# A change to a kernel

A Trainium2 kernel in raw Bass. Each change is traced through the code before it is run; then its result is given, and at the end why.

## The inputs

From the reference program:

~~~python
D_MODEL = 1024
BATCH = 1
SEQ = 256
DEPTH = 2
MEM_LEN = 256
POOL_WIDTH = D_MODEL // 2
POOL_GROUPS = 4
POOL_WINDOWS = (2, 4, 8, 16)
POOL_GROUP_IN = POOL_WIDTH // POOL_GROUPS
POOL_GROUP_OUT = D_MODEL // POOL_GROUPS
CONV_WIDTH = D_MODEL // 2
CONV_KERNEL = 31
IN_COLS = POOL_WIDTH + 2 * CONV_WIDTH + 2 * D_MODEL
N_XHEADS = 4
XHEAD_DIM = D_MODEL // N_XHEADS
D_FF = 2816
N_EXPERTS = 8
TOP_K = 2
N_DENSE = (DEPTH + 1) // 2
N_MOE = DEPTH // 2
EPS = 1e-6
kernel_name = "hybrid_pool_conformer_xattn_moe_trunk"
_drawn_inputs = setup_inputs
def setup_inputs(seed: int = 0) -> dict:
    key = jax.random.key(seed)
    ks = iter(jax.random.split(key, 32))
    f32 = jnp.float32
    def w(shape, fan_in):
        return jax.random.normal(next(ks), shape, f32) * (fan_in ** -0.5)
    def gain(shape):
        return 1.0 + 0.01 * jax.random.normal(next(ks), shape, f32)
    def bias(shape):
        return 0.01 * jax.random.normal(next(ks), shape, f32)
    return {
        "x": jax.random.normal(next(ks), (BATCH, SEQ, D_MODEL), f32),
        "mem": jax.random.normal(next(ks), (BATCH, MEM_LEN, D_MODEL), f32),
        "g_mix": gain((DEPTH, D_MODEL)),
        "w_in": w((DEPTH, D_MODEL, IN_COLS), D_MODEL),
        "w_pool": w((DEPTH, POOL_GROUPS, POOL_GROUP_IN, POOL_GROUP_OUT), POOL_GROUP_IN),
        "pool_scale": 1.0 + 0.02 * jax.random.normal(next(ks), (DEPTH, D_MODEL), f32),
        "w_dw": w((DEPTH, CONV_KERNEL, 1, CONV_WIDTH), CONV_KERNEL),
        "b_dw": bias((DEPTH, CONV_WIDTH)),
        "conv_ln_g": gain((DEPTH, CONV_WIDTH)),
        "conv_ln_b": bias((DEPTH, CONV_WIDTH)),
        "w_conv_out": w((DEPTH, CONV_WIDTH, D_MODEL), CONV_WIDTH),
        "w_mix_out": w((DEPTH, D_MODEL, D_MODEL), D_MODEL),
        "g_xattn": gain((DEPTH, D_MODEL)),
        "g_mem": gain((DEPTH, D_MODEL)),
        "w_xq": w((DEPTH, D_MODEL, D_MODEL), D_MODEL),
        "w_xkv": w((DEPTH, D_MODEL, 2 * D_MODEL), D_MODEL),
        "w_xo": w((DEPTH, D_MODEL, D_MODEL), D_MODEL),
        "g_ffn": gain((DEPTH, D_MODEL)),
        "w_ffn_gu": w((N_DENSE, D_MODEL, 2 * D_FF), D_MODEL),
        "w_ffn_down": w((N_DENSE, D_FF, D_MODEL), D_FF),
        "w_router": w((N_MOE, D_MODEL, N_EXPERTS), D_MODEL),
        "b_router": bias((N_MOE, N_EXPERTS)),
        "w_moe_gu": w((N_MOE, N_EXPERTS, D_MODEL, 2 * D_FF), D_MODEL),
        "w_moe_down": w((N_MOE, N_EXPERTS, D_FF, D_MODEL), D_FF),
        "g_final": gain((D_MODEL,)),
    }
def setup_inputs(seed=0):
    import zlib
    import numpy as np
    out = dict(_drawn_inputs(seed))
    spreads = {}
    factors = {'g_mix': 3.067,
     'conv_ln_g': 6.317,
     'conv_ln_b': 4.026,
     'g_xattn': 8.0,
     'g_mem': 8.0,
     'g_final': 185.002,
     'g_ffn': 8.0,
     'b_router': 64.0}
    for name, (base, spread) in spreads.items():
        noise = np.random.default_rng([zlib.crc32(name.encode()), seed]).standard_normal(out[name].shape)
        drawn = base * np.exp(spread * noise) if base else spread * noise
        out[name] = jnp.asarray(drawn.astype(out[name].dtype))
    for name, factor in factors.items():
        out[name] = (out[name] * factor).astype(out[name].dtype)
    return out
~~~

## The kernel

This version passes the check below. Parts that the changes do not touch are left out, as marked.

~~~python
import math
from contextlib import ExitStack
import concourse.bass as bass
from concourse import mybir
F32 = mybir.dt.float32
F32R = mybir.dt.float32r
I32 = mybir.dt.int32
ALU = mybir.AluOpType
ACT = mybir.ActivationFunctionType
X_AXIS = mybir.AxisListType.X
P = 128
EPS = 1e-6
UNIT = 2048
# ... lines 14 to 19 stand in the diff
        self.of = {}
        self.before = {}
        self.last = [None] * 8
    def add(self, label, bank):
        self.used[bank] += 1
        assert label not in self.of, label
        self.of[label] = (bank, self.used[bank])
        self.before[label], self.last[bank] = self.last[bank], label
def stream_plan(depth, n_blocks):
    units = []
    for L in range(depth):
# ... lines 31 to 45 left out
def ffn_units(L, n_blocks):
    units = []
# ... lines 48 to 52 left out
def expert_units(blocks):
# ... lines 54 to 57 left out
    units = []
# ... lines 59 to 63 left out
def trunk(nc, x, mem, g_mix, w_in, w_pool, pool_scale, w_dw, b_dw, conv_ln_g, conv_ln_b, w_conv_out,
          w_mix_out, g_xattn, g_mem, w_xq, w_xkv, w_xo, g_ffn, w_ffn_gu, w_ffn_down, w_router,
          b_router, w_moe_gu, w_moe_down, g_final, out):
    DEPTH, D = g_mix.shape
    S = x.shape[1]
    KC = D // P
    NT = S // P
    CW = w_dw.shape[3]
    CC = CW // P
    TAPS = w_dw.shape[1]
# ... lines 74 to 80 left out
    NB = FF // FB
    NE = w_moe_gu.shape[1]
    VROWS = 4 * DEPTH * KC + DEPTH * KC + 3 * DEPTH * CC
    assert (D, S, CW, DEPTH, NE) == (1024, 256, 512, 2, 8) and NB * FB == FF and VROWS <= P
    units = stream_plan(DEPTH, NB)
    NA = len(units)
    index = {u: n for n, u in enumerate(units)}
    MW = [1024, 1024, 512, 256]
    MB = len(MW)
# ... lines 90 to 92 left out
    MP = len(PIECES)
    piece = {bh: n for n, bh in enumerate(PIECES)}
    before_block = [sum(c < b for c, h in PIECES) for b in range(MB)]
    moe = expert_units(MW)
# ... lines 97 to 103 stand in the diff
        for b in pieces:
            plan.add(("norm", norm_id(kind, L), b), at[b])
    V_BANK, COUT_BANK, MIX_BANK = (6, 0), 2, (6, 4)
    plan_norm("mix", 0)
    for (kind, L, j) in units:
        if kind in ("a", "b"):
            plan.add((kind, L, j), 2 * j + (kind == "b"))
        elif kind == "pin":
            plan.add((kind, L, j), j)
        elif kind == "gate":
            plan.add((kind, L, j), (2 + j) % 4)
        elif kind == "wpool":
            for b in range(4):
                plan.add((kind, L, b), (6, 7, 4, 5)[b])
# ... lines 118 to 122 left out
        elif kind in ("mix", "xo") and j % 2 == 0:
# ... lines 124 to 139 left out
        if (kind, j) in (("mix", 2), ("q", 0)):
# ... lines 141 to 143 left out
        if (kind, L, j) in (("xo", 1, 3), ("gu", 0, 0)):
# ... lines 145 to 192 left out
    with ExitStack() as ctx:
        def sb(name, shape, dt=F32):
            return ctx.enter_context(nc.sbuf_tensor(name, shape, dt))
        def sem(name):
            return ctx.enter_context(nc.semaphore(name))
        bank = [ctx.enter_context(nc.psum_tensor(f"bank{b}", [P, 512], F32)) for b in range(8)]
        bank_full = [sem(f"bank_full{b}") for b in range(8)]
        arena = sb("arena", [P, RING_M * UNIT])
        raw = [arena[:, s * UNIT:(s + 1) * UNIT] for s in range(RING_M)]
# ... lines 202 to 217 left out
        mem_in = mem_b.rearrange("p (t d) -> p t d", t=NT)
# ... lines 219 to 228 left out
        rows = gate_b[:, 0:3 * P].rearrange("p (r n) -> p r n", r=3)
        WH = sb("WH", [P, HL, UNIT], F32R)
        WL = sb("WL", [P, HL, UNIT], F32R)
        xs = sb("xs", [P, NT, D])
        xn = sb("xn", [P, NT, D])
# ... lines 234 to 249 left out
        hTh, hTl, fin_gain = share([("hTh", [P, 2, S], F32R), ("hTl", [P, 2, S], F32R)],
                                   [("fin_gain", [P, KC, P], F32)])
        XH = sb("XH", [P, KC, S], F32R)
        XL = sb("XL", [P, KC, S], F32R)
# ... lines 254 to 267 left out
        ident = sb("ident", [P, P])
        upper = sb("upper", [P, P])
        ones = sb("ones", [P, P])
        iota = sb("iota", [P, P])
        vec = sb("vec", [P, VROWS + DEPTH * TAPS * CC])
        icnt = sb("icnt", [P, CC, PPAD])
        m16 = sb("m16", [P, CC, PPAD])
        ss = sb("ss", [P, 8, NT, 2])
        mhalf = sb("mhalf", [P, NT])
        vv = sb("vv", [P, 8, NT])
        rs = sb("rs", [P, 8, NT])
# ... lines 279 to 281 left out
        brow = sb("brow", [1, NE])
        bias = sb("bias", [P, NE])
        lgT = PM[0:NE, :, :].rearrange("p a b -> p (a b)")
        rq = sb("rq", [P, NT])
        unused = sb("unused", [P, 4])
# ... lines 287 to 308 left out
        def gcol(kind, L, c):
            return vec[:, GC[kind] + L * KC + c:GC[kind] + L * KC + c + 1]
# ... lines 311 to 315 left out
        raw_landed = [sem(f"raw_landed{s}") for s in range(RING_M)]
        hi_ready, lo_ready, unit_used = sem("hi_ready"), sem("lo_ready"), sem("unit_used")
        x_in = [sem(f"x_in{t}") for t in range(NT)]
        mem_in_s, rows_in, router_in, grow_in, gfin_in = (sem(n) for n in (
            "mem_landed", "rows_in", "router_in", "grow_in", "gfin_in"))
        c_id0, c_id, c_one, c_iota, c_cnt0, c_cnt, c_pad, vec_ready = (sem(n) for n in (
# ... lines 322 to 324 left out
        sq_done, var_ready, rstd_ready, xn_ready, ht_hi, ht_lo = (sem(n) for n in (
# ... lines 326 to 328 left out
        pool_step, pooled_hi, pooled_lo, zp_ready, conv_step = (sem(n) for n in (
            "pool_step", "pooled_hi", "pooled_lo", "zpool_ready", "conv_step"))
        cen_ready, csq_ready, cvar, cstd, crstd, cnorm, csilu, s_hi, s_lo = (sem(n) for n in (
            "conv_centred", "conv_squared", "conv_var", "conv_std", "conv_rstd", "conv_normed", "conv_silu",
            "s_hi", "s_lo"))
        zc_ready, z_ready, z_hi, z_lo, x_add, kT_ready, v_ready, qT_ready = (sem(n) for n in (
            "zc_ready", "z_ready", "z_hi", "z_lo", "x_add", "kT_ready", "v_ready", "qT_ready"))
        mx_ready, nmx_ready, p_exp, rden, p_norm, pT_ready, o_hi, o_lo = (sem(n) for n in (
            "mx_ready", "nmx_ready", "p_exp", "rden", "p_norm", "pT_ready", "o_hi", "o_lo"))
        silu_done, h_ready, hT_hi, hT_lo = (sem(n) for n in ("silu_done", "h_ready", "hT_hi", "hT_lo"))
        tab_ready, xnh_ready, xnl_ready, wr_hi, wr_lo, route, ex_ready, sel_ready = (sem(n) for n in (
            "table_ready", "xnh_ready", "xnl_ready", "wr_hi", "wr_lo", "route", "ex_ready", "sel_ready"))
        zero_ready, rq_ready, lgT_ready = sem("zero_ready"), sem("rq_ready"), sem("lgT_ready")
        zeros_set, xrows_zero, ebase_set, dispatch, xrows_out, xg_in, gate_pair = (sem(n) for n in (
            "zeros_set", "xrows_zeroed", "expert_bases", "dispatch", "rows_dispatched", "rows_loaded",
            "gate_pair"))
        y_out, y_stored, early_go, early_in, early_add = (sem(n) for n in (
            "y_evicted", "y_stored", "early_go", "early_in", "early_added"))
# ... lines 347 to 352 stand in the diff
        POOL_STEPS = 2 + 5 * CC
        def full(label):
            b, k = plan.of[label]
            return bank_full[b], k
# ... lines 357 to 364 left out
        def bk(label):
            return bank[plan.of[label][0]]
# ... lines 367 to 407 left out
        xn_b = xn[:, :, :].rearrange("p t d -> p (t d)")
        s1 = xn_b[:, 0:W1].rearrange("p (c s) -> p c s", c=CC)
        s2 = xn_b[:, W1:W1 + W2].rearrange("p (c s) -> p c s", c=CC - 1)
        XN = {("mix", 0): 0, ("mem", 0): 1, ("mix", 1): 2, ("ffn", 1): 3}
        def xadd(L, stage, i):
# ... lines 413 to 420 stand in the diff
            if kind == "logitsT":
                return lgT_ready, 1
            if kind in ("logits", "rank", "count", "gather"):
                return {"logits": (sel_ready, 4),
# ... lines 425 to 457 left out
        def wsrc(kind, L, j):
            if kind in ("a", "b", "pin", "gate"):
                c0 = {"pin": 0, "a": CW, "b": 2 * CW, "gate": 3 * CW}[kind] + j * 256
                return w_in[L].rearrange("(k p) n -> p k n", p=P)[:, :, c0:c0 + 256]
            if kind in ("k", "q"):
                w = w_xkv if kind == "k" else w_xq
                return w[L].rearrange("(k p) n -> p k n", p=P)[:, :, j * 256:j * 256 + 256]
            if kind == "wpool":
                return w_pool[L].rearrange("g p n -> p g n")
            if kind == "cout":
                return w_conv_out[L].rearrange("(k p) n -> p k n", p=P)[:, :, j * 512:j * 512 + 512]
            if kind in ("mix", "xo", "v"):
                w = {"mix": w_mix_out, "xo": w_xo, "v": w_xkv}[kind]
                c0 = (D if kind == "v" else 0) + (j // 2) * 512
                return w[L].rearrange("(k p) n -> p k n", p=P)[:, 4 * (j % 2):4 * (j % 2) + 4, c0:c0 + 512]
            if kind == "gu":
                return gu_src(w_ffn_gu[L // 2], j)
            return w_ffn_down[L // 2].rearrange("(b k p) n -> b p k n", k=2, p=P)[j]
# ... lines 476 to 478 left out
        def wdst(kind, slot):
            r = raw[slot]
            if kind in ("a", "b", "pin", "gate", "k", "q"):
                return r.rearrange("p (k n) -> p k n", k=8)
            if kind == "wpool":
                return r[:, 0:1024].rearrange("p (g n) -> p g n", g=4)
            if kind == "gu":
                return r.rearrange("p (k s f) -> p k s f", k=4, s=2)
            if kind == "down":
                return r.rearrange("p (k n) -> p k n", k=2)
            return r.rearrange("p (k n) -> p k n", k=4)
        def gathered(b):
            return bank[GATHER_BANK[b]][:, :].rearrange("p (c s) -> p c s", c=2)[:, :, 0:P]
        def rows_T(b):
            return bank[ROWS_BANK[b]][:, :].rearrange("p (c s) -> p c s", c=4)
        def width(n):
            return 1024 if n < NA and units[n][0] == "wpool" else UNIT
        block = ctx.enter_context(nc.Block())
        @block.sync
# ... lines 498 to 513 stand in the diff
                if kind == "gu":
                    for s in range(2):
                        sp.dma_start(dst[:, :, s, :], src[:, :, s, :]).then_inc(raw_landed[n % RING_A], 16)
                else:
                    sp.dma_start(dst, src).then_inc(raw_landed[n % RING_A], 16)
            def load_expert_unit(e, i):
                kind, b, q = moe[i]
                s = i % RING_M
                if kind == "down":
                    w = w_moe_down[0].rearrange("e (b k p) n -> e b p k n", k=2, p=P)
                    src = w[bass.ds(e, 1), F0[b] // 256 + q].rearrange("o p k n -> (o p) k n")
                    sp.dma_start(wdst("down", s), src).then_inc(raw_landed[s], 16)
# ... lines 526 to 528 left out
                if kind == "gu":
                    ks = KC * 128 // fw
                    dst = raw[s].rearrange("p (k s f) -> p k s f", s=2, f=fw)
                    for h in range(2):
                        src = w[bass.ds(e, 1), :, ks * q:ks * q + ks, h, f0:f0 + fw].rearrange("o p k f -> (o p) k f")
                        sp.dma_start(dst[:, :, h, :], src).then_inc(raw_landed[s], 16)
                else:
                    h = 0 if kind == "g" else 1
                    src = w[bass.ds(e, 1), :, 2 * q:2 * q + 2, h, f0:f0 + fw].rearrange("o p k f -> (o p) k f")
# ... lines 538 to 552 left out
            for i in range(RING_M, NM):
                sp.wait_ge(lo_ready, NA + i - RING_M + 1)
                load_expert_unit(0, i)
                if i == 22:
                    sp.wait_ge(xrows_out, 2 * NT * 16)
                    sp.wait_ge(g_lo, 4)
                    sp.dma_start(xg, xblock[1]).then_inc(xg_in, 16)
            sp.wait_ge(nit_ready, 1)
            n = sp.value_load(n_it[0:1, 0:1], min_val=NE - 1, max_val=2 * NE - 1)
            with sp.Fori(1, n) as it:
                for i in range(NM):
                    sp.wait_ge(lo_ready, upto(it, NM, NA + i - RING_M + 1))
# ... lines 565 to 568 left out
                        load_rows(it + 1, it)
            for i in range(NM):
                sp.wait_ge(lo_ready, upto(n, NM, NA + i - RING_M + 1))
                load_expert_unit(NE - 1, i)
                if i == 13:
# ... lines 574 to 583 stand in the diff
        dense_landed = []
        for n, (kind, L, j) in enumerate(units):
            landed[n % RING_A] += LANDS.get(kind, 16)
            dense_landed.append(landed[n % RING_A])
        landed_base = list(landed)
        moe_landed, per_slot = [], [0] * RING_M
        for i, (kind, b, q) in enumerate(moe):
# ... lines 591 to 593 left out
        def _(pool):
            g = nc.gpsimd
            g.memset(ident[:, :], 0.0).then_inc(c_id0, 1)
            g.memset(upper[:, :], 1.0).then_inc(c_id0, 1)
            g.memset(ones[:, :], 1.0).then_inc(c_one, 1)
# ... lines 599 to 702 left out
            last = NE - 1
# ... lines 704 to 721 left out
        def _(act):
            a = nc.scalar
            def hi(n):
                if n >= NA:
                    i = n - NA
                    act.wait_ge(raw_landed[i % RING_M], landed_base[i % RING_M] + moe_landed[i])
                else:
                    act.wait_ge(raw_landed[n % RING_A], dense_landed[n])
                if n >= HL:
                    act.wait_ge(*through(n - HL))
                s = raw[n % RING_A] if n < NA else raw[(n - NA) % RING_M]
                a.activation(WH[:, n % HL, 0:width(n)], s[:, 0:width(n)], ACT.Copy).then_inc(hi_ready, 1)
            def squares(N, src, pieces, ready):
                for i, (m, t) in enumerate(pieces):
                    act.wait_ge(*ready(i, t))
                    ms = slice(m * 512, m * 512 + 512)
                    a.activation(xn[:, t, ms], src[:, t, ms], ACT.Square, scale=D ** -0.5,
                                 accum_out=ss[:, N, t, m:m + 1]).then_inc(sq_done, 1)
            BY_HALF = [(m, t) for m in range(2) for t in range(NT)]
            BY_TILE = [(m, t) for t in range(NT) for m in range(2)]
            def norm_hi(kind, L, pieces=range(4)):
                N = norm_id(kind, L)
                for b in pieces:
                    act.wait_ge(*full(("norm", N, b)))
                    ps = bk(("norm", N, b))[:, :].rearrange("p (c s) -> p c s", c=2)
                    for c in range(2):
                        ins = a.activation(XH[:, 2 * b + c, :], ps[:, c, :], ACT.Copy,
                                           scale=gcol(kind, L, 2 * b + c))
                    ins.then_inc(ht_hi, 1)
            def x_squares(kind, L, stage, m):
                squares(norm_id(kind, L), xs, BY_HALF[2 * m:2 * m + 2],
                        lambda i, t: (x_add, xadd(L, stage, 2 * m + i)))
            def v_copies(L, m):
                for t in range(NT):
                    act.wait_ge(*full(("v", L, m, t)))
                    a.activation(v_sb[:, t, m * 512:m * 512 + 512], bk(("v", L, m, t))[:, :],
                                 ACT.Copy).then_inc(v_ready, 1)
# ... lines 759 to 770 stand in the diff
                if n < NA - 1 and (kind, j) != ("cout", 1):
                    hi(n + 2)
                if (kind, L, j) == ("a", 0, 0):
                    squares(norm_id("mem", 0), mem_in, BY_TILE, lambda i, t: (mem_in_s, 16))
# ... lines 775 to 779 left out
                if kind == "b":
                    if L or j:
                        act.wait_ge(cu_ready, 2 * L + j)
                    act.wait_ge(*full(("b", L, j)))
                    a.activation(sg, bk(("b", L, j))[:, :].rearrange("p (c s) -> p c s", c=2),
                                 ACT.Sigmoid).then_inc(sig_b, 1)
                if kind == "pin":
                    act.wait_ge(*full(("pin", L, j)))
                    if L:
                        act.wait_ge(s_lo, CC * L)
                    a.activation(pu[:, 2 * j:2 * j + 2, PPAD:PPAD + S],
                                 bk(("pin", L, j))[:, :].rearrange("p (c s) -> p c s", c=2),
                                 ACT.Copy).then_inc(pu_ready, 1)
                if kind == "gate":
                    act.wait_ge(*full(("gate", L, j)))
                    a.activation(gates[:, 2 * j:2 * j + 2, :],
                                 bk(("gate", L, j))[:, :].rearrange("p (c s) -> p c s", c=2),
# ... lines 797 to 802 stand in the diff
                                     scale=gcol("mem", ML, c)).then_inc(mT_hi, 1)
                if kind == "k":
                    act.wait_ge(*full(("k", L, j)))
                    a.activation(kT[:, 2 * j:2 * j + 2, :],
                                 bk(("k", L, j))[:, :].rearrange("p (c s) -> p c s", c=2),
                                 ACT.Copy).then_inc(kT_ready, 1)
                    if (L, j) == (1, 0):
                        norm_hi("mix", 1)
                if (kind, j) == ("v", 0):
                    act.wait_ge(cen_ready, L + 1)
                    a.activation(sqc, acc, ACT.Square).then_inc(csq_ready, 1)
                    a.activation(unused[:, 2 * L:2 * L + 1], ones[:, 0:1], ACT.Sqrt)
                if kind == "v" and j == 1:
# ... lines 816 to 822 left out
                    for c in range(CC):
                        act.wait_ge(cnorm, CC * L + c + 1)
                        a.activation(sgc[:, c, :], acc[:, c, :], ACT.Silu, bias=col(LB0, L, CC, c),
                                     scale=col(LG0, L, CC, c)).then_inc(csilu, 1)
# ... lines 827 to 852 left out
                if (kind, j) == ("q", 3):
                    act.wait_ge(rq_ready, L + 1)
                    for b in range(4):
                        act.wait_ge(nmx_ready, 4 * L + b + 1)
                        for h in range(2):
                            i = 2 * b + h
                            a.activation(prob[:, i, :], bk(("score", L, b))[:, h * S:h * S + S], ACT.Exp,
                                         bias=smx[:, 1, i:i + 1], scale=rq[:, b // 2:b // 2 + 1],
                                         accum_out=smx[:, 2, i:i + 1]).then_inc(p_exp, 1)
# ... lines 862 to 918 left out
            def turn_scalar(turn, last):
# ... lines 920 to 941 left out
                for i, (kind, b, q) in enumerate(moe):
# ... lines 943 to 960 left out
                    if (kind, b) == ("down", MB - 1):
                        act.wait_ge(y_stored, upto(turn, 16, 16))
                        for m in range(2):
                            act.wait_ge(*mfull(("y", m), turn))
                            if last:
                                a.activation(yh[:, m, :], bank[3 + m][:, :], ACT.Copy).then_inc(y_hi, 1)
                            else:
                                a.activation(ysb[:, m * 512:m * 512 + 512], bank[3 + m][:, :],
                                             ACT.Copy).then_inc(y_out, 1)
            with act.Fori(0, n) as it:
                act.wait_ge(tab_ready, it + 1)
                a.activation(cnts[:, 3:4], cnts[:, 2:3], ACT.Silu).then_inc(tab_ready, 1)
                turn_scalar(it, False)
# ... lines 974 to 986 stand in the diff
            dve.wait_ge(c_cnt0, 1 + CC)
            v.reciprocal(icnt[:, :, :], m16[:, :, :]).then_inc(c_cnt, 1)
            def lo(n):
                dve.wait_ge(hi_ready, n + 1)
                s = raw[n % RING_A] if n < NA else raw[(n - NA) % RING_M]
                w = width(n)
                v.tensor_tensor(WL[:, n % HL, 0:w], s[:, 0:w], WH[:, n % HL, 0:w].bitcast(F32),
                                ALU.subtract).then_inc(lo_ready, 1)
            def norm_var(N):
                dve.wait_ge(sq_done, 4 * N + 4)
                v.scalar_tensor_tensor(vv[:, N, :], ss[:, N, :, 0], EPS, ss[:, N, :, 1], ALU.add,
                                       ALU.add).then_inc(var_ready, 1)
            def norm_scale(N, src):
                norm_var(N)
                dve.wait_ge(rstd_ready, N + 1)
                for t in range(NT):
                    v.tensor_scalar(xn[:, t], src[:, t], rs[:, N, t:t + 1], None, ALU.mult).then_inc(xn_ready, 1)
            def norm_lo(kind, L, pieces=range(4)):
                N = norm_id(kind, L)
                for b in pieces:
                    dve.wait_ge(ht_hi, 4 * N + b + 1)
                    ps = bk(("norm", N, b))[:, :].rearrange("p (c s) -> p c s", c=2)
                    for c in range(2):
                        k = 2 * b + c
                        ins = v.scalar_tensor_tensor(XL[:, k, :], ps[:, c, :], gcol(kind, L, k),
                                                     XH[:, k, :].bitcast(F32), ALU.mult, ALU.subtract)
                    ins.then_inc(ht_lo, 1)
            conv_n = [0]
            def conv_taps(L, count):
                for _ in range(count):
# ... lines 1017 to 1022 left out
                    if k == 0:
                        if c % 2 == 0:
                            dve.wait_ge(cu_ready, 2 * L + half + 1)
                        v.tensor_scalar(acc[:, c, :], cu[:, c, 0:S], tap(L, 0, c), col(BD0, L, CC, c),
                                        ALU.mult, ALU.add).then_inc(conv_step, 1)
                    else:
                        dve.wait_ge(conv_step, conv_n[0] - 1)
                        v.scalar_tensor_tensor(acc[:, c, :], cu[:, c, k:k + S], tap(L, k, c), acc[:, c, :],
                                               ALU.mult, ALU.add).then_inc(conv_step, 1)
                    conv_n[0] += 1
            def add_x(L, stage, kind, halves):
                for m in halves:
                    for t in range(NT):
                        label = (kind, L, m, t)
# ... lines 1037 to 1062 stand in the diff
                    conv_taps(L, 5)
                if (kind, j) == ("a", 1):
                    conv_taps(L, 7)
                if kind == "pin":
                    conv_taps(L, 4 if (L, j) == (0, 0) else 8)
                if kind == "gate":
                    conv_taps(L, 8)
                if (kind, L, j) in (("pin", 0, 0), ("gu", 0, 5)):
                    ML = 0 if kind == "pin" else 1
                    for c in range(KC):
                        dve.wait_ge(mT_hi, 8 * ML + c + 1)
                        v.scalar_tensor_tensor(mTl[:, c, :], memT[:, c, :], gcol("mem", ML, c),
                                               mTh[:, c, :].bitcast(F32), ALU.mult,
                                               ALU.subtract).then_inc(mT_lo, 1)
                if kind == "wpool":
                    for b in range(4):
                        dve.wait_ge(*full(("wpool", L, b)))
# ... lines 1080 to 1133 left out
                if (kind, j) == ("q", 1):
                    N = norm_id("xattn", L)
# ... lines 1136 to 1280 left out
            def turn_vector(turn, last):
# ... lines 1282 to 1303 left out
                def add_early(p):
                    j, m = divmod(p, 2)
                    t = j % NT
                    ms = slice(m * 512, m * 512 + 512)
                    if p == 0:
                        dve.wait_ge(early_in, 2 * NT * 16)
                    if j >= NT:
                        dve.wait_ge(early_add, p - 2 * NT + 1)
                    v.scalar_tensor_tensor(xs[:, t, ms], early[j][:, ms], early_gate[:, j:j + 1], xs[:, t, ms],
                                           ALU.mult, ALU.add).then_inc(early_add, 1)
                for i, (kind, b, q) in enumerate(moe):
# ... lines 1315 to 1329 left out
                    if (kind, b, q) == ("down", MB - 2, 1) and not last:
                        rows_lo(1)
                    if last and (kind, b, q) == ("u", 0, 0):
                        v.tensor_copy(cur[:, 0, :], slotT[:, :, bass.ds(n, 1)].rearrange("p t o -> p (t o)")
                                      ).then_inc(cur_ready, 1)
                        dve.wait_ge(cur_ready, 1)
# ... lines 1336 to 1343 stand in the diff
                            v.tensor_tensor(yl[:, m, :], bank[3 + m][:, :], yh[:, m, :].bitcast(F32),
                                            ALU.subtract).then_inc(y_lo, 1)
            with dve.Fori(0, n) as it:
                turn_vector(it, False)
# ... lines 1348 to 1350 left out
            for r in range(4):
                m, t = divmod(r, 2)
                dve.wait_ge(*scattered(r, n))
                xv = xs[:, t, m * 512:m * 512 + 512]
                v.scalar_tensor_tensor(xv, bank[SC_BANK[r]][:, :], cur[:, 1, t:t + 1], xv,
# ... lines 1356 to 1373 stand in the diff
            def claim(label):
                if plan.before[label]:
                    pe.wait_ge(*read(plan.before[label]))
                return bank[plan.of[label][0]]
            def done(ins, label):
                ins.then_inc(bank_full[plan.of[label][0]], 1)
            def mm3(out, ah, al, bh, bl, start, stop, shared=False):
                te.matmul(out, ah, bh, start=start, stop=False, skip_group_check=shared)
                te.matmul(out, ah, bl, start=False, stop=False, skip_group_check=shared)
                return te.matmul(out, al, bh, start=False, stop=stop, skip_group_check=shared)
            def split(n):
                pe.wait_ge(lo_ready, n + 1)
                return WH[:, n % HL, :], WL[:, n % HL, :]
            def to_feature_major(kind, L, src, ready, pieces=range(4)):
                for b in pieces:
                    label = ("norm", norm_id(kind, L), b)
                    ps = claim(label)
                    for c in range(2):
                        for t in range(NT):
                            pe.wait_ge(*ready(t))
                            k = 2 * b + c
                            ins = te.transpose(ps[:, c * S + t * P:c * S + t * P + P],
                                               src[:, t, k * P:k * P + P], ident[:, :])
                    done(ins, label)
            def norm_T(kind, L):
                to_feature_major(kind, L, xn, lambda t: (xn_ready, 2 * XN[kind, L] + t + 1))
            def x_T(kind, L, stage, m):
                N, pieces = norm_id(kind, L), (2 * m, 2 * m + 1)
                ps = {b: claim(("norm", N, b)) for b in pieces}
                for t in range(NT):
                    pe.wait_ge(x_add, xadd(L, stage, 2 * m + t))
                    for b in pieces:
                        for c in range(2):
                            k = 2 * b + c
                            ins = te.transpose(ps[b][:, c * S + t * P:c * S + t * P + P],
                                               xs[:, t, k * P:k * P + P], ident[:, :])
                        if t == NT - 1:
# ... lines 1411 to 1424 stand in the diff
                wl = wl.rearrange("p (k n) -> p k n", k=k_chunks)
                for ct in range(cols // P):
                    if ct % 2 == 0:
                        lab = label(ct // 2)
                        ps = claim(lab)
                    o = ps[:, (ct % 2) * S:(ct % 2) * S + S]
                    cs = slice(ct * P, ct * P + P)
                    for k in range(k_chunks):
                        if ready and ct == 0:
                            pe.wait_ge(*ready(k))
                        ins = mm3(o, wh[:, k, cs], wl[:, k, cs], right_h[:, k, :], right_l[:, k, :],
# ... lines 1436 to 1441 stand in the diff
                wl = wl.rearrange("p (k n) -> p k n", k=KC)
                ps = claim(("q", L, j)) if (c, chunks[0]) == (0, 0) else bk(("q", L, j))
                for k in chunks:
                    if (j, c) == (0, 0):
                        pe.wait_ge(ht_lo, 4 * norm_id("xattn", L) + k // 2 + 1)
                    ins = mm3(ps[:, c * S:c * S + S], wh[:, k, c * P:c * P + P], wl[:, k, c * P:c * P + P],
                              XH[:, k, :], XL[:, k, :], k == 0 and (j > 1 or c == 0),
# ... lines 1449 to 1451 left out
            def token_major(n, kind, L, j, left_h, left_l, ready=None):
                wh, wl = split(n)
                wh = wh.rearrange("p (k n) -> p k n", k=4)
                wl = wl.rearrange("p (k n) -> p k n", k=4)
                m, kh = divmod(j, 2)
                for t in range(NT):
# ... lines 1458 to 1460 left out
                    for k in range(4):
                        kk = 4 * kh + k
                        if ready and t == 0:
                            pe.wait_ge(*ready(kk))
                        ins = mm3(ps[:, :], left_h[:, kk, ts], left_l[:, kk, ts], wh[:, k, :], wl[:, k, :],
                                  kk == 0, kk == KC - 1)
                    if kh == 1:
                        done(ins, label)
# ... lines 1469 to 1475 stand in the diff
                        norm_T("mem", 0)
                elif kind == "wpool":
                    pe.wait_ge(pooled_lo, 2 * L + 2)
                    wh, wl = split(n)
                    for b in range(4):
                        ps = claim((kind, L, b))
                        for c in range(2):
                            cs = slice(b * 256 + c * P, b * 256 + c * P + P)
# ... lines 1484 to 1532 left out
                elif kind == "gu":
                    b = j // 2
                    wh, wl = split(n)
                    wh = wh.rearrange("p (k n) -> p k n", k=4)
                    wl = wl.rearrange("p (k n) -> p k n", k=4)
                    for t in range(NT):
# ... lines 1539 to 1541 left out
                        for k in range(4):
                            kk = 4 * (j % 2) + k
# ... lines 1544 to 1787 left out
~~~

## The check

Each version is built for the chip and then run in the instruction-level simulator with its race detector on. The run must end, and the outputs must be finite and agree with the reference within bounds. A version can fail by a data race, a semaphore race, a deadlock, NaN or inf, wrong values, a read of memory that it has not written, or a refusal by the build. The simulator fills memory that was never written with NaN and refuses most reads of bytes that still belong to an earlier tile.

## Change 1, to the kernel above

~~~diff
--- before.py
+++ after.py
@@ -14,6 +14,8 @@
 RING_A = 4
 RING_M = 11
 HL = 3
+EARLY_AT = (13, 14, 17, 18, 21, 22, 25, 26)
+WARM_UP = (14, 4)
 class BankPlan:
     def __init__(self):
         self.used = [0] * 8
@@ -97,7 +99,8 @@
     NM = len(moe)
     assert NM % RING_M == 0 and NM % HL == 0
     plan = BankPlan()
-    plan.add(("vec",), 0)
+    plan.add(("vec",), 3)
+    plan.add(("vec2",), 3)
     def norm_id(kind, L):
         return {"mix": (0, 4), "mem": (1, 1), "xattn": (2, 5), "ffn": (3, 6), "final": (7, 7)}[kind][L]
     def plan_norm(kind, L, at=(4, 5, 6, 7), pieces=range(4)):
@@ -347,6 +350,8 @@
         nit_ready, cur_ready, PM_ready, PMr_ready, PT_ready, g_hi, g_lo, y_hi, y_lo, out_ready, stored = (
             sem(n) for n in ("nit_ready", "cur_ready", "PM_ready", "PMr_ready", "PT_ready", "gather_hi",
                              "gather_lo", "y_hi", "y_lo", "out_ready", "stored"))
+        first_half, hi_half, lo_half, gmix_in, x1_scaled, even_hi, even_lo = (sem(n) for n in (
+            "first_half", "hi_half", "lo_half", "gmix_in", "x1_scaled", "even_hi", "even_lo"))
         gained, out_scaled = sem("gained"), sem("out_scaled")
         ROUTE_DIFF, ROUTE_RANK, ROUTE_COUNT = 10, 13, 16
         DISPATCH_STEPS = 20
@@ -413,8 +418,8 @@
             return 12 * L + {"mix": 0, "xo": 4, "ffn": 8}[stage] + i + 1
         def read(label):
             kind, *r = label
-            if kind == "vec":
-                return vec_ready, 1
+            if kind in ("vec", "vec2"):
+                return vec_ready, 1 if kind == "vec" else 4
             if kind == "norm":
                 N, b = r
                 return (ht_hi if N == norm_id("mem", 0) else ht_lo), 4 * N + b + 1
@@ -498,16 +503,21 @@
         def _(sp):
             for t in range(NT):
                 sp.dma_start(xs[:, t, :], x[0].rearrange("(t p) d -> p t d", p=P)[:, t]).then_inc(x_in[t], 16)
-            sp.dma_start(wdst("a", 0), wsrc(*units[0])).then_inc(raw_landed[0], 16)
-            r = 0
-            for src in (g_mix, g_xattn, g_mem, g_ffn, pool_scale, b_dw, conv_ln_g, conv_ln_b):
+            sp.dma_start(rows[0:DEPTH * KC, 0, :], g_mix.rearrange("l (k p) -> (l k) p", p=P)).then_inc(gmix_in, 16)
+            sp.dma_start(wdst("a", 0)[:, 0:4], wsrc(*units[0])[:, 0:4]).then_inc(first_half, 16)
+            sp.dma_start(wdst("a", 0)[:, 4:8], wsrc(*units[0])[:, 4:8]).then_inc(raw_landed[0], 16)
+            sp.dma_start(wdst("b", 1), wsrc(*units[1])).then_inc(raw_landed[1], 16)
+            r = DEPTH * KC
+            for src in (g_xattn, g_mem, g_ffn, pool_scale, b_dw, conv_ln_g, conv_ln_b):
                 v = src.rearrange("l (k p) -> (l k) p", p=P)
                 sp.dma_start(rows[r:r + v.shape[0], 0, :], v).then_inc(rows_in, 16)
                 r += v.shape[0]
             sp.dma_start(rows[0:TAPS * CC, 1:1 + DEPTH, :],
                          w_dw.rearrange("l k o (c p) -> (k o c) l p", p=P)).then_inc(rows_in, 16)
             sp.dma_start(brow[:, :], b_router).then_inc(rows_in, 16)
-            for n, (kind, L, j) in list(enumerate(units))[1:]:
+            for n, (kind, L, j) in list(enumerate(units))[2:]:
+                if n == 3:
+                    sp.dma_start(mem_in, mem[0].rearrange("(t p) d -> p t d", p=P)).then_inc(mem_in_s, 16)
                 if n >= RING_A:
                     sp.wait_ge(lo_ready, n - RING_A + 1)
                 dst, src = wdst(kind, n % RING_A), wsrc(kind, L, j)
@@ -574,10 +584,11 @@
                     store_y(n - 1, n)
             sp.dma_start(fin_gain[:, :, :], g_final.rearrange("(o k p) -> o k p", o=1, p=P).to_broadcast([P, KC, P])
                          ).then_inc(gfin_in, 16)
-            for m in range(2):
-                sp.wait_ge(out_ready, m + 1)
-                sp.dma_start(out[0].rearrange("(t p) d -> p t d", p=P)[:, 1, m * 512:m * 512 + 512],
-                             xn[:, 1, m * 512:m * 512 + 512]).then_inc(stored, 16)
+            for r in range(1, 4):
+                m, t = divmod(r, 2)
+                sp.wait_ge(out_ready, r)
+                sp.dma_start(out[0].rearrange("(t p) d -> p t d", p=P)[:, t, m * 512:m * 512 + 512],
+                             xn[:, t, m * 512:m * 512 + 512]).then_inc(stored, 16)
             sp.wait_ge(stored, 4 * 16)
         LANDS = {"gu": 32}
         landed = [0] * RING_M
@@ -759,12 +770,24 @@
             def copy_hi(out, in_, full_label, s):
                 act.wait_ge(*full(full_label))
                 a.activation(out, in_, ACT.Copy).then_inc(s, 1)
-            squares(norm_id("mix", 0), xs, BY_TILE, lambda i, t: (x_in[t], 16))
-            hi(0)
-            act.dma_start(mem_in, mem[0].rearrange("(t p) d -> p t d", p=P)).then_inc(mem_in_s, 16)
+            act.wait_ge(c_one, 1)
+            a.activation(unused[:, 0:1], ones[:, 0:1], ACT.Square)
+            act.wait_ge(x_in[0], 16)
+            a.activation(xn[:, 0, :], xs[:, 0, :], ACT.Square, scale=D ** -0.5,
+                         accum_out=ss[:, 0, 0, 0:1]).then_inc(sq_done, 2)
+            act.wait_ge(first_half, 16)
+            a.activation(WH[:, 0, 0:1024], raw[0][:, 0:1024], ACT.Copy).then_inc(hi_half, 1)
+            act.wait_ge(rstd_ready, 1)
+            a.activation(xn[:, 1, :], xs[:, 1, :], ACT.Copy, scale=rs[:, 0, 1:2]).then_inc(x1_scaled, 1)
             act.wait_ge(vec_ready, 1)
-            act.wait_ge(c_one, 1)
-            norm_hi("mix", 0)
+            for b in range(4):
+                act.wait_ge(*full(("norm", 0, b)))
+                for c in range(2):
+                    a.activation(XH[:, 2 * b + c, :], bk(("norm", 0, b))[:, c * S:c * S + S], ACT.Copy,
+                                 scale=gcol("mix", 0, 2 * b + c)).then_inc(ht_hi if c else even_hi, 1)
+                if b == 1:
+                    act.wait_ge(raw_landed[0], 16)
+                    a.activation(WH[:, 0, 1024:2048], raw[0][:, 1024:2048], ACT.Copy).then_inc(hi_ready, 1)
             act.dma_start(wr[:, :, :], w_router[0].rearrange("(k p) e -> p k e", p=P)).then_inc(router_in, 16)
             hi(1)
             for n, (kind, L, j) in enumerate(units):
@@ -797,6 +820,7 @@
                                  ACT.Sigmoid).then_inc(gate_ready, 1)
                 if (kind, L, j) in (("b", 0, 1), ("gu", 0, 5)):
                     ML = 0 if kind == "b" else 1
+                    act.wait_ge(vec_ready, 4)
                     act.wait_ge(ht_hi, 4 * norm_id("mem", 0) + 4)
                     for c in range(KC):
                         a.activation(mTh[:, c, :], memT[:, c, :], ACT.Copy,
@@ -974,13 +998,12 @@
             turn_scalar(n, True)
             squares(norm_id("final", 0), xs, BY_HALF, lambda i, t: (x_add, xadd(1, "ffn", i)))
             act.wait_ge(rstd_ready, norm_id("final", 0) + 1)
-            for m in range(2):
-                ms = slice(m * 512, m * 512 + 512)
-                act.wait_ge(gained, 2 * m + 1)
-                a.activation(xn[:, 0, ms], xs[:, 0, ms], ACT.Copy, scale=rs[:, norm_id("final", 0), 0:1]
-                             ).then_inc(out_scaled, 1)
-                act.wait_ge(out_scaled, m + 1)
-                act.dma_start(out[0].rearrange("(t p) d -> p t d", p=P)[:, 0, ms], xn[:, 0, ms]).then_inc(stored, 16)
+            ms = slice(0, 512)
+            act.wait_ge(gained, 1)
+            a.activation(xn[:, 0, ms], xs[:, 0, ms], ACT.Copy, scale=rs[:, norm_id("final", 0), 0:1]
+                         ).then_inc(out_scaled, 1)
+            act.wait_ge(out_scaled, 1)
+            act.dma_start(out[0].rearrange("(t p) d -> p t d", p=P)[:, 0, ms], xn[:, 0, ms]).then_inc(stored, 16)
         @block.vector
         def _(dve):
             v = nc.vector
@@ -1037,26 +1060,47 @@
                         dve.wait_ge(*full(label))
                         v.tensor_tensor(xs[:, t, m * 512:m * 512 + 512], xs[:, t, m * 512:m * 512 + 512],
                                         bk(label)[:, :], ALU.add).then_inc(x_add, 1)
-            norm_scale(norm_id("mix", 0), xs)
-            lo(0)
+            dve.wait_ge(x_in[1], 16)
+            v.scalar_tensor_tensor(xn[:, 1, :], xs[:, 1, :], 1.0 / D, xs[:, 1, :], ALU.mult, ALU.mult,
+                                   accum_out=ss[:, 0, 1, 0:1]).then_inc(sq_done, 2)
+            dve.wait_ge(sq_done, 4)
+            v.tensor_scalar(vv[:, 0, :], ss[:, 0, :, 0], EPS, None, ALU.add).then_inc(var_ready, 1)
             dve.wait_ge(*full(("vec",)))
-            v.tensor_copy(vec[:, 0:VROWS], bank[0][:, 0:VROWS]).then_inc(c_cnt, 1)
-            v.tensor_copy(bias[:, :], bank[0][:, 504:504 + NE]).then_inc(c_cnt, 1)
-            v.tensor_copy(vec[:, VROWS:], bank[0][:, P:P + DEPTH * TAPS * CC]).then_inc(vec_ready, 1)
+            v.tensor_copy(vec[:, 0:DEPTH * KC], bank[3][:, 0:DEPTH * KC]).then_inc(vec_ready, 1)
+            dve.wait_ge(rstd_ready, 1)
+            v.tensor_scalar(xn[:, 0], xs[:, 0], rs[:, 0, 0:1], None, ALU.mult).then_inc(xn_ready, 2)
+            dve.wait_ge(hi_half, 1)
+            v.tensor_tensor(WL[:, 0, 0:1024], raw[0][:, 0:1024], WH[:, 0, 0:1024].bitcast(F32),
+                            ALU.subtract).then_inc(lo_half, 1)
             dve.wait_ge(vec_ready, 1)
-            dve.wait_ge(c_cnt, 3)
-            norm_lo("mix", 0)
+            for b in range(4):
+                for c in range(2):
+                    kk = 2 * b + c
+                    dve.wait_ge(ht_hi if c else even_hi, b + 1)
+                    v.scalar_tensor_tensor(XL[:, kk, :], bk(("norm", 0, b))[:, c * S:c * S + S], gcol("mix", 0, kk),
+                                           XH[:, kk, :].bitcast(F32), ALU.mult,
+                                           ALU.subtract).then_inc(ht_lo if c else even_lo, 1)
+                if b == 1:
+                    dve.wait_ge(hi_ready, 1)
+                    v.tensor_tensor(WL[:, 0, 1024:2048], raw[0][:, 1024:2048], WH[:, 0, 1024:2048].bitcast(F32),
+                                    ALU.subtract).then_inc(lo_ready, 1)
             lo(1)
             for n, (kind, L, j) in enumerate(units):
                 if n < NA - 1 and (kind, j) not in (("cout", 1), ("q", 0)):
                     lo(n + 2)
                 if (kind, L, j) == ("a", 0, 0):
+                    dve.wait_ge(*full(("vec2",)))
+                    R0 = DEPTH * KC
+                    v.tensor_copy(vec[:, R0:VROWS], bank[3][:, R0:VROWS]).then_inc(vec_ready, 1)
+                    v.tensor_copy(bias[:, :], bank[3][:, 504:504 + NE]).then_inc(vec_ready, 1)
+                    v.tensor_copy(vec[:, VROWS:], bank[3][:, P:P + DEPTH * TAPS * CC]).then_inc(vec_ready, 1)
                     norm_scale(norm_id("mem", 0), mem_in)
                     dve.sem_inc(ht_lo, 4)
                 if kind == "b":
                     dve.wait_ge(sig_b, 2 * L + j + 1)
                     dve.wait_ge(*full(("a", L, j)))
                     dve.wait_ge(c_pad, 2)
+                    dve.wait_ge(vec_ready, 4)
                     v.tensor_tensor(cu[:, 2 * j:2 * j + 2, PAD:PAD + S],
                                     bk(("a", L, j))[:, :].rearrange("p (c s) -> p c s", c=2), sg,
                                     ALU.mult).then_inc(cu_ready, 1)
@@ -1336,8 +1380,8 @@
                         for t in range(NT):
                             ins = v.tensor_scalar(PM[:, t, :], iota[:, :], cur[:, 0, t:t + 1], None, ALU.is_equal)
                         ins.then_inc(PM_ready, 1)
-                    if last and 16 <= i < 24:
-                        add_early(i - 16)
+                    if last and i in EARLY_AT:
+                        add_early(EARLY_AT.index(i))
                     if last and (kind, b) == ("down", MB - 1):
                         for m in range(2):
                             dve.wait_ge(y_hi, m + 1)
@@ -1356,18 +1400,17 @@
                                        ALU.mult, ALU.add).then_inc(x_add, 1)
             N = norm_id("final", 0)
             dve.wait_ge(gfin_in, 16)
-            for r in range(4):
+            dve.wait_ge(sq_done, 4 * N + 1)
+            xv = xs[:, 0, 0:512].rearrange("p (c s) -> p c s", c=4)
+            v.tensor_tensor(xv, xv, fin_gain[:, 0:4, :], ALU.mult).then_inc(gained, 1)
+            norm_var(N)
+            dve.wait_ge(rstd_ready, N + 1)
+            for r in range(1, 4):
                 m, t = divmod(r, 2)
-                dve.wait_ge(sq_done, 4 * N + r + 1)
-                if r == 3:
-                    norm_var(N)
-                xv = xs[:, t, m * 512:m * 512 + 512].rearrange("p (c s) -> p c s", c=4)
-                v.tensor_tensor(xv, xv, fin_gain[:, 4 * m:4 * m + 4, :], ALU.mult).then_inc(gained, 1)
-            dve.wait_ge(rstd_ready, N + 1)
-            dve.wait_ge(gained, 4)
-            for m in range(2):
                 ms = slice(m * 512, m * 512 + 512)
-                v.tensor_scalar(xn[:, 1, ms], xs[:, 1, ms], rs[:, N, 1:2], None, ALU.mult).then_inc(out_ready, 1)
+                v.scalar_tensor_tensor(xn[:, t, ms].rearrange("p (c s) -> p c s", c=4),
+                                       xs[:, t, ms].rearrange("p (c s) -> p c s", c=4), rs[:, N, t:t + 1],
+                                       fin_gain[:, 4 * m:4 * m + 4, :], ALU.mult, ALU.mult).then_inc(out_ready, 1)
         @block.tensor
         def _(pe):
             te = nc.tensor
@@ -1411,14 +1454,24 @@
                             done(ins, ("norm", N, b))
             pe.wait_ge(c_id, 2)
             pe.wait_ge(c_one, 1)
-            norm_T("mix", 0)
-            pe.wait_ge(rows_in, 16 * (8 + 1 + 1))
+            for i in range(WARM_UP[0]):
+                te.matmul(bank[2][:, 0:P], ident[:, :], ident[:, :], start=True, stop=True)
+            pe.wait_ge(gmix_in, 16)
             ps = claim(("vec",))
-            te.transpose(ps[:, 0:VROWS], rows[0:VROWS, 0, :], ident[0:VROWS, 0:VROWS])
-            R = TAPS * CC
-            for L in range(DEPTH):
-                te.transpose(ps[:, P + L * R:P + L * R + R], rows[0:R, 1 + L, :], ident[0:R, 0:R])
-            done(te.matmul(ps[:, 504:504 + NE], ones[0:1, :], brow[0:1, :], start=True, stop=True), ("vec",))
+            R0 = DEPTH * KC
+            done(te.transpose(ps[:, 0:R0], rows[0:R0, 0, :], ident[0:R0, 0:R0]), ("vec",))
+            for i in range(WARM_UP[1]):
+                te.matmul(bank[2][:, 0:P], ident[:, :], ident[:, :], start=True, stop=True)
+            to_feature_major("mix", 0, xn, lambda t: (x1_scaled, 1) if t else (xn_ready, 1))
+            def other_vectors():
+                pe.wait_ge(gmix_in, 16)
+                pe.wait_ge(rows_in, 16 * (7 + 1 + 1))
+                ps = claim(("vec2",))
+                te.transpose(ps[:, 0:VROWS], rows[0:VROWS, 0, :], ident[0:VROWS, 0:VROWS])
+                R = TAPS * CC
+                for L in range(DEPTH):
+                    te.transpose(ps[:, P + L * R:P + L * R + R], rows[0:R, 1 + L, :], ident[0:R, 0:R])
+                done(te.matmul(ps[:, 504:504 + NE], ones[0:1, :], brow[0:1, :], start=True, stop=True), ("vec2",))
             def feature_major(n, label, right_h, right_l, k_chunks, cols, ready=None):
                 wh, wl = split(n)
                 wh = wh.rearrange("p (k n) -> p k n", k=k_chunks)
@@ -1436,6 +1489,19 @@
                                   k == 0, k == k_chunks - 1)
                     if ct % 2 == 1:
                         done(ins, lab)
+            def first_unit():
+                wh = WH[:, 0, :].rearrange("p (k n) -> p k n", k=KC)
+                wl = WL[:, 0, :].rearrange("p (k n) -> p k n", k=KC)
+                ps = claim(("a", 0, 0))
+                for k in range(KC):
+                    if k % 4 == 0:
+                        pe.wait_ge(*((lo_ready, 1) if k else (lo_half, 1)))
+                    pe.wait_ge(ht_lo if k % 2 else even_lo, k // 2 + 1)
+                    for ct in range(2):
+                        cs = slice(ct * P, ct * P + P)
+                        ins = mm3(ps[:, ct * S:ct * S + S], wh[:, k, cs], wl[:, k, cs], XH[:, k, :], XL[:, k, :],
+                                  (k, ct) == (0, 0), (k, ct) == (KC - 1, 1), True)
+                done(ins, ("a", 0, 0))
             def q_part(L, j, c, chunks):
                 wh, wl = split(index["q", L, j])
                 wh = wh.rearrange("p (k n) -> p k n", k=KC)
@@ -1469,7 +1535,10 @@
                 if kh == 0:
                     ins.then_inc(unit_used, 1)
             for n, (kind, L, j) in enumerate(units):
-                if kind in ("a", "b", "pin", "gate"):
+                if n == 0:
+                    first_unit()
+                    other_vectors()
+                elif kind in ("a", "b", "pin", "gate"):
                     feature_major(n, lambda i: (kind, L, j), XH, XL, KC, 256, (kind, j) == ("a", 0) and
                                   (lambda k: (ht_lo, 4 * norm_id("mix", L) + k // 2 + 1)))
                     if (kind, L, j) == ("b", 0, 0):
~~~

### Trace

1. Hunks in order.
- Constants `EARLY_AT`, `WARM_UP = (14, 4)`.
- Plan: `("vec",)` moves to bank 3, `("vec2",)` is added there.
- Seven new semaphores.
- `read`: vec gives `vec_ready` 1, vec2 gives 4.
- SP start: `g_mix` on `gmix_in`, unit 0 in two halves, unit 1 early, `mem_in` moved to SP before n = 3.
- SP end: three stores on `out_ready` r.
- ACT start: whole-row square, half hi copies, `x1_scaled`, `even_hi`.
- ACT: `vec_ready` 4 before `mTh`.
- ACT end: one scale and store.
- DVE start: tile 1 square, `vv[:, 0]`, split `vec` copies, half lo, `even_lo`.
- DVE: `vec_ready` 4 before `cu`; `add_early` trips moved; final gain fused.
- PE: warm-ups in bank 2, two-part vector transposes, `first_unit`, `other_vectors`.

2. Counts. `sq_done` is 2 + 2 = 4 after norm 0, which fits `4 * N + 4`. `xn_ready` rises by 2, so mem (XN = 1) still waits 3 and 4. `ht_hi` and `ht_lo` each reach 4 through c = 1. `hi_ready` and `lo_ready` get 1 for unit 0 from the second half. `raw_landed[0]` gets 16 for unit 0, equal to `dense_landed[0]`. `rows_in` takes 6 + 1 + 1 = 8 DMAs from SP only if six vectors remain: g_xattn, g_mem, g_ffn, pool_scale, b_dw, conv_ln_g, conv_ln_b are seven, so 7 + 1 + 1 = 9 DMAs, 144, matching `16 * (7 + 1 + 1)`. `stored`: 3 from SP plus 1 from ACT gives 64.

3. Jumped values. `then_inc(xn_ready, 2)` takes the semaphore 0 to 2, and PE waits `(xn_ready, 1)`. Can different increments meet it? The first increment is the one writer of `xn[:, 0]`, and later ones come from the same DVE queue. `sq_done` 4 needs both +2 increments. The next `sq_done` increments (mem squares) come on ACT after `rstd_ready` 1, which follows `var_ready`, which follows that wait. The target is unambiguous, though 1 is a value the semaphore never holds exactly; how the detector treats that, the Trainium skill does not say.

4. `xn[:, 1]`. DVE writes it as scratch, ACT rewrites it after `rstd_ready` 1. Chain: DVE square, `sq_done` 4, `var_ready`, the Pool step (left out), `rstd_ready`. Ordered. `xn[:, 0]`: ACT scratch write, then DVE write after the same chain. The mem squares into `xn` come after ACT waited `full(("norm", 0, 3))`, so the transposes have finished. `ss[:, 0, :, 1]` is now never written, and the new `tensor_scalar` reads only index 0.

5. `accum_out` on `scalar_tensor_tensor`. The Trainium skill, VectorE: DVE Perf Modes, describes ops that also write their accumulator as two instructions. Whether this builder form reduces by add is not printed. With add, `(x / D) * x` summed is the mean square, as on ACT with `scale=D ** -0.5`.

6. Bank 3. PE writes columns 0:16 and increments `bank_full[3]` to 1. DVE copies, `vec_ready` becomes 1. `claim(("vec2",))` waits `read(("vec",))` = `vec_ready` 1, then writes 0:104, 128:376 and 504:512 (VROWS = 64 + 16 + 24 = 104; 128 + 2·124 = 376). DVE waits `full(("vec2",))` = 2. The next user, `("b", 0, 1)` in bank 2·1 + 1 = 3, claims on `vec_ready` 4, reached only after all three copies. No other engine touches the bank meanwhile.

7. Bank 2 warm-ups. They read `ident` after `c_id` 2. The first labelled user is `("a", 0, 1)`, a PE matmul with `start=True` on the same queue. The Trainium skill, PSUM — Partial Sum Buffer, states that matmuls start and complete in program order. No reader sees the warm-up data.

8. `first_unit`, bank 0. At (k, ct) = (0, 0) `start=True` clears the bits of the whole bank and writes columns 0:256. At (0, 1) `start=False` meets clear bits on 256:512 and overwrites, then later trips add. No second `start` falls in bank 0, since vec left it. Waits: k = 0 `lo_half`, `even_lo` 1; k = 3 `ht_lo` 2; k = 4 `lo_ready` 1, `even_lo` 3; k = 7 `ht_lo` 4. Chunks 0:4 are columns 0:1024 of the slot. XH and WH are covered through the DVE waits on `even_hi`/`ht_hi` and `hi_half`/`hi_ready`.

9. `unit_used`. Does `first_unit` omit an increment that `feature_major` makes? The printed tail of `feature_major` has only `done(ins, lab)`, and no line is missing between it and `first_unit`. `through(0)` is left out.

10. Norm banks 4 to 7, ACT against DVE. ACT reads bank b columns 0:256 (c = 0), increments `even_hi`, then at once reads columns 256:512 (c = 1). DVE waits only `even_hi` b + 1 and reads columns 0:256 of the same bank, all 128 partitions. What orders that read against ACT's c = 1 read? ACT has no wait on `even_lo`; DVE does not wait `ht_hi` until c = 1. For b = 0: `even_hi` = 1 releases DVE on bank 4 while ACT's second copy of bank 4 is running. The same holds for b = 1, 2, 3. The old `norm_lo` waited `ht_hi`, raised on the last copy of the bank, and that protection is gone. The Trainium skill, PSUM — Partial Sum Buffer, says two engines on one bank and quadrant at once collide, read against read and on disjoint columns included. This is an unordered PSUM bank conflict.

11. `vec` readers. `gcol("mix", 0, ·)` lies in columns 0:16, covered by `vec_ready` 1 on both engines. Taps follow the `vec_ready` 4 wait in kind "b". Deadlock? DVE's `full(("vec2",))` wait comes after `lo(2)`; PE reaches it after `first_unit`, which needs only earlier DVE work. `hi(2)` needs unit 2, issued without a wait. No cycle shows.

12. `mem_in` is issued on SP with no wait, at an earlier point than before; the buffer `mem_b` is defined in lines left out.

13. Final stage. DVE gains `xs[:, 0, 0:512]` after `sq_done` 4N + 1. The fused ops run after `norm_var` (4N + 4) and `rstd_ready`, writing `xn` quarters (m, t) = (0,1), (1,0), (1,1), disjoint from ACT's (0,0). `out_ready` r matches each store in DVE order. `EARLY_AT` needs i up to 26; `i == 22` already exists and NM is a multiple of 33, so all eight run. The point where `early_in` is raised is left out.

14. Weighing. Counts, bank 3 and the shared group close on printed lines. Step 10 leaves ACT and DVE on one norm bank with nothing between them, at the kernel's start, on every schedule. The jumped `xn_ready` value comes slightly earlier but has one source. The forecast is a data race by bank conflict; a pass follows only if the detector ignores read against read in a bank.

Verdict before the run: it fails with a data race (chance of passing: 42 in 100).

### Result

The version failed with a data race.

~~~text
PsumBankConflict: PSUM bank conflict (core 0): DVE READ(bank4) and the earlier Activation READ(bank4) both use PSUM bank 4, partitions 0-31, and nothing orders them: the earlier instruction is Activation instruction #6 and engine DVE is only synchronized with Activation instructions through #5.
Prior Instruction I-1098 : ACT Activation out=[dt.float32r@XH_set+256:[[2048, 128], [1, 256]]] in=[dt.float32@bank4_set+256:[[512, 128], [1, 256]], 0, dt.float32@vec_set+1:[[352, 128], [1, 1]], 0] func=ActivationFunctionType.Copy  update:S[ht_hi]++1
Current Instruction I-2492 : DVE TensorScalarPtr wait:S[even_hi]>=1 out=[dt.float32r@XL_set:[[2048, 128], [1, 256]]] in=[dt.float32@bank4_set:[[512, 128], [1, 256]], dt.float32@vec_set:[[352, 128], [1, 1]], dt.float32@XH_set:[[2048, 128], [1, 256]]] op0=AluOpType.mult reverse0=False op1=AluOpType.subtract reverse1=False apply_transpose=False is_tensor_scalar_addr=False is_scalar_tensor_tensor=True is_tensor_tensor_scan=False negate_second_output=False  update:S[even_lo]++1
~~~

## Trying a fix

Step 10 found this. The pair is ACT's c = 1 copy, which reads `bank4` at +256 and raises `ht_hi`, and DVE's c = 0 read, released by `even_hi` >= 1: Activation #6, with DVE synchronized only through #5. A repair must hold DVE's first read of each norm bank until ACT's last; `even_lo` can stay.

~~~diff
--- before.py
+++ after.py
@@ -1077,5 +1077,5 @@
                 for c in range(2):
                     kk = 2 * b + c
-                    dve.wait_ge(ht_hi if c else even_hi, b + 1)
+                    dve.wait_ge(ht_hi, b + 1)
                     v.scalar_tensor_tensor(XL[:, kk, :], bk(("norm", 0, b))[:, c * S:c * S + S], gcol("mix", 0, kk),
                                            XH[:, kk, :].bitcast(F32), ALU.mult,
~~~

`ht_hi` b + 1 follows both ACT reads of bank 4 + b and both `XH` writes, so all four banks are covered. ACT waits for no `even_lo`, so no cycle arises; `even_hi` is still raised but no longer waited on. `first_unit` keeps its chunk-by-chunk waits. What remains open was hidden by the early stop: the sum in `accum_out`, and any left-out wait that counts `c_cnt` to 3. A pass is more likely than not. Chance of passing: 77 in 100.

The patched version passed the check.

The pass confirms that DVE's two waits on `ht_hi` b + 1 cure the conflict on the four norm banks; the patched version was not run on a chip. Given up is the overlap of DVE's even chunk with ACT's odd copy of the same bank. `even_lo` stays, but the `even_hi` increment now serves no wait and could go. The forecast's doubt about `c_cnt` was a guess at left-out lines; nothing hung. The try's "must" was too strict: the two reads only have to be ordered, so a wait by ACT for `even_lo` before its c = 1 copy would order them as well (not run).

## Why change 1 failed

Two engines may not use one PSUM bank and quadrant at once, read against read and disjoint columns included: the message and the Trainium skill, PSUM — Partial Sum Buffer, agree. In the original kernel `norm_hi` put `ins.then_inc(ht_hi, 1)` on the bank's last copy and `norm_lo` waited for it. That page says colliding readers mostly get wrong data, so on a chip the results would be at risk where the reads overlap (not run).

The trace in hindsight. Step 10 decided it. The result settles step 14's doubt: the detector counts read against read in a bank. Step 3 calls the DVE instruction the one writer of `xn[:, 0]`, which is false: ACT's square writes it first as scratch, as step 4 says, and is ordered before it. Step 3's jumped `xn_ready` is safe: a wait for at least 1 is met by the first increment, and the later ones on the same DVE queue are ordered after it; the patched version keeps it and passes. Step 12's "at an earlier point than before" holds only as to waits: the load no longer stands behind ACT's waits for `x_in` and unit 0, while on SP it follows units 1 and 2, so no printed line fixes its time. Whether its wait-free issue is safe rests on left-out `mem_b`. Steps 4, 5, 9 and 13 rested on left-out lines or unprinted builder behaviour; the patch leaves those places as they were, and the pass, with values inside the bounds, speaks for them without printing the lines.

To carry over. When a hand-off semaphore between two of TensorE, ACT and DVE is made finer than one PSUM bank, check what the first engine's next instruction touches: if it still reads or writes the same bank and quadrant and nothing else orders it against the second engine's access, the two conflict, even when both are reads on disjoint columns.
